# A change to a kernel

A Trainium2 kernel in raw Bass. Each change is traced through the code before it is run; then its result is given, and at the end why.

## The inputs

From the reference program:

~~~python
D_MODEL = 1024
BATCH = 1
SEQ = 256
DEPTH = 1
GRID_W = 64
CTX_LEN = 256
NORM_EPS = 1e-6
N_MOD = 6
NA_HEADS = 16
NA_HEAD_DIM = 64
NA_WIDTH = NA_HEADS * NA_HEAD_DIM
NA_KH = 8
NA_KW = 16
ROPE_BASE = 10000.0
SSD_WIDTH = 2 * D_MODEL
SSD_HEAD_DIM = 64
SSD_HEADS = SSD_WIDTH // SSD_HEAD_DIM
SSD_GROUPS = 4
SSD_STATE = 128
SSD_CONV = 5
SSD_CHUNK = 128
SSD_XBC = SSD_WIDTH + 2 * SSD_GROUPS * SSD_STATE
N_EXPERTS = 16
EXPERT_FF = 2048
EC_CAPACITY_FACTOR = 2
IN_COLS = 3 * NA_WIDTH + SSD_WIDTH + SSD_XBC + 2 * SSD_HEADS + 2 * D_MODEL
DEPTH_2 = 2
HEAD_DIM = 64
A_HEADS = 4
A_VDIM = 2 * HEAD_DIM
B_HEADS = 8
B_BRANCHES = ((128, 1), (512, 4), (2048, 16))
B_BLOCK = 128
C_HEADS = 16
C_Q_RANK = 384
C_KV_RANK = 256
C_NOPE = 64
C_ROPE = 32
C_VDIM = 64
C_SCALE = (C_NOPE + C_ROPE) ** -0.5
IDX_HEADS = 8
IDX_DIM = 64
IDX_ROPE = 32
TOPK_MAX = 256
Q_BLOCK = 128
D_FF = 4 * D_MODEL
PLE_DIM = 256
ROPE_THETA = 10000.0
EPS = 1e-6
N_EVEN = (DEPTH_2 + 1) // 2
F32 = jnp.float32
def setup_inputs(seed=0):
    out = dict(first_inputs(seed))
    for name, value in second_inputs(seed + 1).items():
        if name != "x":
            out[name + "_2"] = value
    return out
def setup_inputs(seed=0):
    import zlib
    import numpy as np
    out = dict(_drawn_inputs(seed))
    spreads = {}
    factors = {'norm_post_ffn': 3.268,
     'na_rpb': 7.136,
     'ssd_d_skip': 4.442,
     'g_cq_2': 2.743,
     'g_ckv_2': 5.435}
    for name, (base, spread) in spreads.items():
        noise = np.random.default_rng([zlib.crc32(name.encode()), seed]).standard_normal(out[name].shape)
        drawn = base * np.exp(spread * noise) if base else spread * noise
        out[name] = jnp.asarray(drawn.astype(out[name].dtype))
    for name, factor in factors.items():
        out[name] = (out[name] * factor).astype(out[name].dtype)
    return out
~~~

## The kernel

This version passes the check below. Parts that the changes do not touch are left out, as marked.

~~~python
from contextlib import ExitStack
import numpy as np
import concourse.bass as bass
from concourse import mybir
F32 = mybir.dt.float32
F32R = mybir.dt.float32r
ALU = mybir.AluOpType
ACT = mybir.ActivationFunctionType
AX = mybir.AxisListType
P = 128
L = 256
TT = L // P
D = 1024
KT = D // P
# ... lines 15 to 24 left out
NE, FF, CAP = 16, 2048, 32
# ... lines 26 to 29 left out
DFF = 4096
# ... lines 31 to 96 left out
def layouts(v):
# ... lines 98 to 138 left out
    for n, kt in (("gate", 2), ("up", 2), ("down", 4)):
# ... lines 140 to 161 left out
def build(nc, d, out):
    es = ExitStack()
    with es:
        def sb(name, shape, dt=F32):
            return es.enter_context(nc.sbuf_tensor(name, shape, dt))
        def sem(name):
            return es.enter_context(nc.semaphore(name))
# ... lines 169 to 174 left out
        def parts_in_work(name, shape, at):
            return nc.alloc_sbuf_tensor_at(name, shape, F32R, offset=work_at + 4 * at)
# ... lines 177 to 197 left out
        bank = [es.enter_context(nc.psum_tensor(f"bank{i}", [P, 512], F32)) for i in range(8)]
# ... lines 199 to 211 left out
            def take(self, *dims):
                n = int(np.prod(dims))
                v = work[:, self.at:self.at + n]
                self.at += n
                assert self.at <= self.end, self.at
                if len(dims) == 1:
                    return v
                names = "abcde"[:len(dims)]
                return v.rearrange(f"p ({' '.join(names)}) -> p {' '.join(names)}", **dict(zip(names, dims)))
        first_in, pcol_in, ctx_in = sem("first_in"), sem("pcol_in"), sem("ctx_in")
        tables_in = sem("tables_in")
        N_TABLES = 5
        x_in = sem("x_in")
        slot_full = [sem(f"slot_full{i}") for i in range(SLOTS)]
        chunk_used = sem("chunk_used")
        stage_end = sem("stage_end")
        gemm_ready, gemm_freed = sem("gemm_ready"), sem("gemm_freed")
        rows_ready = sem("rows_ready")
        dve_step, act_step, pool_step = sem("dve_step"), sem("act_step"), sem("pool_step")
        grow_in, grow_loaded = sem("grow_in"), sem("grow_loaded")
        sT_ready, ada_ready, ada_copied, ada_cols = (sem(n) for n in (
            "sT_ready", "ada_ready", "ada_copied", "ada_cols"))
        eps_pads_ready = sem("eps_pads_ready")
        gdiag_ready, grow_ready = sem("gdiag_ready"), sem("grow_ready")
        sq_done, std_done, xn_done, tr_ready = (sem(n) for n in ("sq_done", "std_done", "xn_done", "tr_ready"))
        post_squared, post_gained, post_std, x_done, norm_std, norm_done, turn_ready, hn_made = (sem(n) for n in (
            "post_squared", "post_gained", "post_std", "x_done", "norm_std", "norm_done", "turn_ready", "hn_made"))
        raw_ready, swap_ready, swap_freed, rope_done = (sem(n) for n in (
            "raw_ready", "swap_ready", "swap_freed", "rope_done"))
        bias_in = [sem(f"bias_in{i}") for i in range(BIASES)]
        att_scores, att_biased, att_exp, att_probs, att_turned, att_copied, att_out, att_stored = (sem(n) for n in (
            "att_scores", "att_biased", "att_exp", "att_probs", "att_turned", "att_copied", "att_out", "att_stored"))
        counts = {}
        def stepper(eng, s):
            def link(ins):
                counts[id(s)] = counts.get(id(s), 0) + 1
                ins.then_inc(s, 1)
                eng.wait_ge(s, counts[id(s)])
            return link
# ... lines 251 to 260 left out
        GROUP, groups = {}, 0
# ... lines 262 to 324 left out
        UPS, DOWNS = DFF // 256, DFF // 512
# ... lines 326 to 328 left out
        pp_ready, pp_taken = sem("pp_ready"), sem("pp_taken")
        def second_layer_chunks(l, w_o):
            rows_chunks(f"o{l}", w_o)
            chunk(f"pp{l}", d["w_ple_proj"][l, 0, 0], 2, D, (pp_ready, 4 * (l + 1)))
            for i in range(UPS):
                chunk(f"up{l}{i}", d["w_mlp_in"][l, 0, i], KT, 256,
                      (gemm_ready, GROUP[f"up{l}"] + 2 * i + 2), True)
# ... lines 336 to 362 left out
        hi_made, lo_made = sem("hi_made"), sem("lo_made")
# ... lines 364 to 367 left out
        def split_upper(act, name):
            c = CHUNK[name]
            act.wait_ge(slot_full[c % SLOTS], slot_count(c))
            act.copy(halves_of(name, ring_parts)[1], halves_of(name, ring)[0]).then_inc(hi_made, 1)
        def split_lower(dve, name):
            lo, hi = halves_of(name, ring_parts)
            dve.wait_ge(hi_made, SPLIT.index(name) + 1)
            dve.tensor_tensor(lo, halves_of(name, ring)[0], hi, ALU.subtract).then_inc(lo_made, 1)
        PIECE = 512
        def split_lower_pool(pool, name):
            lo, hi = halves_of(name, ring_parts)
# ... lines 379 to 381 left out
            for c in range(0, kt * n, PIECE):
                ins = pool.tensor_tensor(lo[:, c:c + PIECE], whole[:, c:c + PIECE], hi[:, c:c + PIECE], ALU.subtract)
# ... lines 384 to 388 left out
        def split_chunk(pe, name):
            _, kt, n, _ = chunks[CHUNK[name]]
            pe.wait_ge(lo_made, SPLIT.index(name) + 1)
            lo, hi = (x.rearrange("p (t n) -> p t n", t=kt) for x in halves_of(name, ring_parts))
            return hi, lo
        def product3(pe, out, a, b, start, stop):
            pe.matmul(out, a[0], b[0], start=start, stop=False)
            pe.matmul(out, a[0], b[1], start=False, stop=False)
            return pe.matmul(out, a[1], b[0], start=False, stop=stop)
# ... lines 398 to 402 left out
        def feat_groups(pe, name, blocks, rows, t0, t1, first, n_groups, ready=None):
            for i in range(n_groups):
# ... lines 405 to 409 left out
                for k in range(KT):
                    if ready is not None and i == 0:
                        ready(pe, k)
                    last = product3(pe, bank[n % 4][:, 0:t1 - t0], [x[:, k, c:c + P] for x in w], [x[:, k, t0:t1] for x in rows],
                                    k == 0, k == KT - 1)
                last.then_inc(gemm_ready, 1)
        def token_groups(pe, name, rows, tiles, first):
            for u in range(2):
                w = split_chunk(pe, f"{name}_{u}")
                for i in range(tiles):
# ... lines 420 to 422 left out
                    for k in range(4):
                        last = product3(pe, bank[n % 4][:, :], [x[:, 4 * u + k, i * P:(i + 1) * P] for x in rows], [x[:, k, :] for x in w],
# ... lines 425 to 453 left out
        def rows_product(pe, name, rows, before_last):
            for t in range(TT):
                for h in range(2):
# ... lines 457 to 461 left out
                    for k in range(KT):
                        last = pe.matmul(bank[4 + 2 * t + h][:, :], rows[:, k, t * P:(t + 1) * P], w[:, k, :], start=k == 0, stop=k == KT - 1)
                    last.then_inc(rows_ready, 1)
        def rows_product3(pe, name, rows, before_last):
            for t in range(TT):
                for h in range(2):
                    for u in range(2):
                        if t == TT - 1 and h == 1 and u == 1:
                            before_last(pe)
                        w = split_chunk(pe, f"{name}{h}{u}")
                        for k in range(4):
                            last = product3(pe, bank[4 + 2 * t + h][:, :], [x[:, 4 * u + k, t * P:(t + 1) * P] for x in rows],
                                            [x[:, k, :] for x in w], u == 0 and k == 0, u == 1 and k == 3)
                    last.then_inc(rows_ready, 1)
        MERGE, EXPERTS, ATTENTION, MLP, PLE, LATENT = range(6)
        POSTED, NORMED = [0, 1, 2, 3, 5, 6], [0, 1, 2, 4, 5]
        x_halves = [[xres[:, t, 512 * h:512 * h + 512] for h in range(2)] for t in range(TT)]
        hn = work[:, 0:KT * L].rearrange("p (k l) -> p k l", k=KT)
        hn_hi = parts_in_work("hn_hi", [P, KT, L], 0)
        xnm = work[:, KT * L:KT * L + TT * D].rearrange("p (t n) -> p t n", t=TT)
        AFTER_N = KT * L + TT * D
        hn_lo = parts_in_work("hn_lo", [P, KT, L], AFTER_N)
        def root_of_rows(act, halves, junk, c, done, squared=None, first=0):
            link = stepper(act, act_step)
            for h, (ready, n, src) in enumerate(halves):
                act.wait_ge(ready, n)
                square = act.activation(junk[h], src, ACT.Square, accum_out=small[:, c + h:c + h + 1])
                if squared is None:
                    link(square)
                else:
                    square.then_inc(squared, 1)
# ... lines 493 to 499 left out
        def norm_dve(dve, end, t):
            link = stepper(dve, dve_step)
# ... lines 502 to 531 left out
        def turned_tile(dve, end, t, mul=None, parts=False):
            link = stepper(dve, dve_step)
            for j in range(2):
# ... lines 535 to 544 left out
                link(dve.tensor_tensor(hn_hi[:, 4 * j:4 * j + 4, t * P:(t + 1) * P], src, m, ALU.mult))
                for k in range(4):
                    i = 4 * j + k
                    ins = dve.scalar_tensor_tensor(hn_lo[:, i, t * P:(t + 1) * P], src[:, k, :], mul[:, i:i + 1],
                                                   hn_hi[:, i, t * P:(t + 1) * P], ALU.mult, ALU.subtract)
# ... lines 550 to 571 left out
        def residual(dve, end, tmp, t):
            link = stepper(dve, dve_step)
# ... lines 574 to 577 left out
            for h in range(2):
                x = x_halves[t][h]
                dve.scalar_tensor_tensor(x, tmp[:, 2 * t + h, :], small[:, c:c + 1], x, ALU.mult, ALU.add).then_inc(x_done, 1)
# ... lines 581 to 601 left out
        hT_hi = parts_in_work("hT_hi", [P, KT, 2 * L], 0)
# ... lines 603 to 614 left out
        whole_made, upper_made = sem("whole_made"), sem("upper_made")
        x_taken, ctx_taken, x_made, ctx_made = sem("x_taken"), sem("ctx_taken"), sem("x_made"), sem("ctx_made")
        mul1_ready, first_halves = sem("mul1_ready"), sem("first_halves")
# ... lines 618 to 620 left out
        def first_norm(dve, i, src, xn):
            link = stepper(dve, dve_step)
# ... lines 623 to 635 left out
        def whole_rows(dve, i, k):
            dve.tensor_scalar((x_whole, c_whole)[i][:, k, :], (xT, cT)[i][:, k, :], mul1[:, i, k:k + 1],
                              (mod, modc)[i][:, k:k + 1], ALU.mult, ALU.add).then_inc(whole_made, 1)
        def lower_rows(eng, i, k, made):
            eng.wait_ge(whole_made, KT * i + k + 1)
            eng.wait_ge(upper_made, KT * i + k + 1)
            eng.tensor_tensor(hT_lo[:, k, i * L:(i + 1) * L], (x_whole, c_whole)[i][:, k, :], hT_hi[:, k, i * L:(i + 1) * L],
                              ALU.subtract).then_inc(made, 1)
        def ada_act(act):
# ... lines 645 to 653 left out
            hi, whole = halves_of("q0_0", ring_parts)[1], halves_of("q0_0", ring)[0]
            act.copy(hi[:, 0:1024], whole[:, 0:1024]).then_inc(first_halves, 1)
            act.copy(hi[:, 1024:2048], whole[:, 1024:2048]).then_inc(hi_made, 1)
# ... lines 657 to 665 left out
        def take_ctx(act, g):
            act.wait_ge(tr_ready, 4 + g + 1)
            act.copy(cT[:, 2 * g:2 * g + 2, :], bank[6 + g % 2][:, :].rearrange("p (k l) -> p k l", k=2)).then_inc(ctx_taken, 1)
# ... lines 669 to 673 left out
        def ada_pool(pool):
            lo, hi = halves_of("q0_0", ring_parts)
            whole = halves_of("q0_0", ring)[0]
            pool.wait_ge(hi_made, 1)
            for c in range(1024, 2048, PIECE):
                ins = pool.tensor_tensor(lo[:, c:c + PIECE], whole[:, c:c + PIECE], hi[:, c:c + PIECE], ALU.subtract)
# ... lines 680 to 683 left out
        def ada_set(pe, i, b, row=0):
# ... lines 685 to 687 left out
            for k in range(KT):
                j = k % 4
                last = pe.matmul(b[32 * j:32 * j + 32, :], sT[:, k, left:left + 32], w[:, k, :], start=k < 4 and row == 0, stop=k >= 4,
                                 tile_position=(0, 32 * j), skip_group_check=True)
            return last
        def ada_turn(pe, rows, b, at):
            for i in range(4):
                c = at + 2 * ADA_SET * i
                last = pe.matmul(b[:, c:c + 2 * ADA_SET], rows[:, i * P:(i + 1) * P], pick[:, :], start=True, stop=True)
# ... lines 697 to 714 left out
        def ada_dve(dve):
            link = stepper(dve, dve_step)
# ... lines 717 to 720 left out
            link(dve.tensor_reduce(pick[:, :], p4[:, 0:2 * ADA_SET, :], AX.X, ALU.add))
# ... lines 722 to 728 left out
            lo, hi = halves_of("q0_0", ring_parts)
            dve.wait_ge(first_halves, 1)
            dve.tensor_tensor(lo[:, 0:1024], halves_of("q0_0", ring)[0][:, 0:1024], hi[:, 0:1024], ALU.subtract).then_inc(lo_made, 1)
# ... lines 732 to 734 left out
            link(dve.tensor_tensor(by_block(mod[:, 0:n]), turned_cols(bank[4], 0, 0), by_block(pc("b_ada", 0, n)), ALU.add))
            dve.scalar_tensor_tensor(mul1[:, 0, :], mod[:, 8:16], 1.0, pc("pre_mix", 0, 8), ALU.add, ALU.mult).then_inc(mul1_ready, 1)
# ... lines 737 to 743 left out
            link(dve.tensor_tensor(by_block(modc[:, :]), turned_cols(bank[4], 0, 1), by_block(pc("b_ada", 0, n)), ALU.add))
            dve.scalar_tensor_tensor(mul1[:, 1, :], modc[:, 8:16], 1.0, pc("pre_mix", 0, 8), ALU.add, ALU.mult).then_inc(mul1_ready, 1)
# ... lines 746 to 751 left out
        def ada_rest_dve(dve):
            link = stepper(dve, dve_step)
# ... lines 754 to 756 left out
            for h in range(2):
                link(dve.tensor_tensor(by_block(mod[:, n0 + n * h:n0 + n * h + n]), turned_cols(bank[5], L + 2 * n * h, 0),
                                       by_block(pc("b_ada", n0 + n * h, n)), ALU.add))
            link(dve.scalar_tensor_tensor(mul2[:, :], mod[:, 32:40], 1.0, pc("pre_ffn", 0, 8), ALU.add, ALU.mult))
# ... lines 761 to 764 left out
            link(dve.tensor_reduce(router_sum, moved.rearrange("p k e -> p e k"), AX.X, ALU.add))
# ... lines 766 to 776 left out
        def grow_out(copy, eng, i):
            for h in range(2):
                eng.wait_ge(grow_ready, 2 * i + h + 1)
                copy(grow[:, 512 * h:512 * h + 512], bank[4 + h][:, :]).then_inc(grow_in, 1)
# ... lines 781 to 791 left out
        def rope_act(act, group, extra=None):
# ... lines 793 to 797 left out
            if extra is not None:
                dst, src = extra
                link = stepper(act, act_step)
                link(act.copy(dst, src))
            act.copy(raw[:, n % 2, :], gemm_bank(group)[:, 0:L]).then_inc(gemm_freed, 1)
# ... lines 803 to 809 left out
        def roped_groups(pe, name, rows, t1, swap, between, ready=None, extra={}):
            n = GROUP[name]
            for b in range(4):
                feat_groups(pe, name, b, rows, 0, t1, n + b, 1, ready if b == 0 else None)
# ... lines 814 to 819 left out
        def rope_dve(dve, cos, sin, outs):
            link = stepper(dve, dve_step)
# ... lines 822 to 829 left out
            for i, (dst, p0, p1) in enumerate(outs):
                ins = dve.tensor_tensor(dst, rp[p0:p1, 0, :], rp[p0:p1, 1, :], ALU.add)
# ... lines 832 to 878 left out
        def att_dve(dve, A, after, lam_of=None, between={}):
            link = stepper(dve, dve_step)
            n = A.units * A.parts
            def bias(i):
# ... lines 883 to 887 left out
                dve.tensor_tensor_reduce(out=A.s(i)[:, 0:w], in0=A.score_bank(i)[:, 0:w], in1=A.bias(u), scale=-A.scale, scalar=3e38,
                                         op0=ALU.add, op1=ALU.min, accum_out=stat[:, LEAST, i % SOFT:i % SOFT + 1]).then_inc(att_biased, 1)
            def probs(i):
# ... lines 891 to 898 left out
                else:
                    dve.scalar_tensor_tensor(pr, e, share, lam_of[1][:, 0:w], ALU.mult, ALU.add).then_inc(att_probs, 1)
# ... lines 901 to 919 left out
        def att_act(act, A, turned_free, between={}):
            n = A.units * A.parts
            for step in range(n + TURN):
# ... lines 923 to 932 left out
                if 0 <= i < n and i % A.parts == A.parts - 1:
# ... lines 934 to 937 left out
                    act.copy(A.turned(u), A.turned_bank(u)[:, 0:k * P].rearrange("p (k q) -> p k q", q=P)).then_inc(att_copied, 1)
# ... lines 939 to 1002 left out
        def first_queries(pe):
            x = [t[:, :, 0:L] for t in hT]
            def add(w, b, k, i, first=False, last=False):
                return pe.matmul(bank[b][:, 0:L], w[:, k, b % 2 * P:b % 2 * P + P], x[i][:, k, :], start=first, stop=last,
                                 skip_group_check=True)
            def parts(name):
                lo, hi = (v.rearrange("p (t n) -> p t n", t=KT) for v in halves_of(name, ring_parts))
                return hi, lo
            hi, lo = parts("q0_0")
            pe.wait_ge(hi_made, SPLIT.index("q0_0") + 1)
            for k in range(KT):
                pe.wait_ge(upper_made, k + 1)
                for b in (0, 1):
                    add(hi, b, k, 0, first=k == 0)
            pe.wait_ge(lo_made, SPLIT.index("q0_0") + 1)
            for k in range(KT):
                if k == KT // 2:
                    pe.wait_ge(first_halves, 2)
                for b in (0, 1):
                    add(lo, b, k, 0)
            for k in range(KT):
                pe.wait_ge(x_made, k + 1)
                for b in (0, 1):
                    last = add(hi, b, k, 1, last=k == KT - 1)
                    if k == KT - 1:
                        last.then_inc(gemm_ready, 1)
            hi, lo = parts("q0_1")
# ... lines 1030 to 1083 left out
        def first_half_act(act):
# ... lines 1085 to 1103 left out
            act.copy(ada_more[:, 0, :], bank[7][:, :]).then_inc(ada_copied, 1)
# ... lines 1105 to 1107 left out
        def take_values(act, hf):
            for i in range(4):
                g = GROUP[f"v{hf}"] + i
                act.wait_ge(gemm_ready, g + 1)
                act.copy(v_na[:, i, :], bank[g % 4][:, :]).then_inc(gemm_freed, 1)
# ... lines 1113 to 1174 left out
        def second_rest_act(act):
# ... lines 1176 to 1180 left out
            act.copy(ada_more[:, 1, :], bank[5][:, :]).then_inc(ada_copied, 1)
# ... lines 1182 to 1286 left out
        (dt_rest, dt_table, dt_ready, acs_at_ready, acs_done, dt_made, at_done, ctxw_done,
         sums_out) = (sem(n) for n in (
            "dt_rest", "dt_table", "dt_ready", "acs_at_ready", "acs_done", "dt_made", "at_done",
            "ctxw_done", "sums_out"))
        (pad_zero, conv_done, conv_silu, xt_ready, xt_done, xw_done, h0_ready, h0_done, yoff_ready, yoff_done, cb_ready,
         cb_done, seg_lowered, seg_exp, seg_done, y_ready, y_gated, y_sq, y_tot, y_std, y_norm) = (sem(n) for n in (
# ... lines 1293 to 1295 left out
        abc_in = [sem(f"abc_in{i}") for i in range(2)]
# ... lines 1297 to 1307 left out
        merged = sem("merged")
        o_gates_y_rounded, o_y_made = sem("o_gates_y_rounded"), sem("o_y_made")
# ... lines 1310 to 1314 left out
        row_turned, row_turned_act = sem("row_turned"), sem("row_turned_act")
# ... lines 1316 to 1327 left out
        def dt_rows_act(act):
            act.wait_ge(dt_made, 1)
            act.copy(dtT, bank[5][0:2 * SSD_HEADS, 0:2 * L]).then_inc(dt_table, 1)
# ... lines 1331 to 1370 left out
        def dt_exponents_dve(dve):
# ... lines 1372 to 1374 left out
            dve.tensor_tensor(dt_x, ps, heads[:, 64:128].unsqueeze(1).broadcast_to([P, 4, 64]), ALU.add).then_inc(gemm_freed, 1)
            dve.wait_ge(gemm_freed, n + 1)
            dve.scalar_tensor_tensor(dt_na, dt_x, -1.0, dt_x, ALU.mult, ALU.min).then_inc(dt_rest, 1)
        def dt_quotients_dve(dve):
            link = stepper(dve, dve_step)
            dve.wait_ge(dt_table, 3)
            dve.tensor_scalar(dt_u, dt_e, 1.0, None, ALU.add).then_inc(dt_rest, 1)
# ... lines 1382 to 1424 left out
        def pair_product(pe, g, blk):
# ... lines 1426 to 1430 left out
            for t in range(TT):
                pe.matmul(o[:, t * P:(t + 1) * P], yoff[:, t, blk * P:(blk + 1) * P], ident, start=t == 0, stop=False,
                          skip_group_check=True)
# ... lines 1434 to 1532 left out
        def ssd_act(act):
# ... lines 1534 to 1556 left out
            def take_block(g, b):
# ... lines 1558 to 1564 left out
                act.copy(cin[:, m % 2, 0:s, 2:L + 2], gemm_bank(n)[:, 0:s * L].rearrange("p (s l) -> p s l", s=s)).then_inc(gemm_freed, 1)
# ... lines 1566 to 1578 left out
            def take_b_rows(g):
                act.wait_ge(xt_ready, 5 * g + 5)
                act.wait_ge(xt_done, 5 * g + 4)
                act.copy(bst, bank[6][:, 0:2 * P].rearrange("p (t n) -> p t n", t=TT)).then_inc(xt_done, 1)
            def take_states(g):
                for dr in range(2):
                    act.wait_ge(h0_ready, 2 * g + dr + 1)
                    act.copy(h0[:, dr, :], bank[6 + dr][:, :]).then_inc(h0_done, 1)
# ... lines 1587 to 1598 left out
            def take_gate(i):
                n = GROUP["gates"] + i
                act.wait_ge(gemm_ready, n + 1)
                act.copy(gT[:, i, :], bank[n % 4][:, 0:L]).then_inc(gemm_freed, 1)
# ... lines 1603 to 1682 left out
            act.copy(oT_hi[:, :, :], oT).then_inc(o_gates_y_rounded, 1)
            for i in range(13, GATES):
                take_gate(i)
        def ssd_dve(dve):
            link = stepper(dve, dve_step)
# ... lines 1688 to 1691 left out
            def convolve(g, b):
# ... lines 1693 to 1698 left out
                link(dve.tensor_scalar(c, x[:, :, 0:L], pc("conv_w", m * CONV), pc("conv_b", m), ALU.mult, ALU.add))
                for k in range(1, CONV):
                    ins = dve.scalar_tensor_tensor(c, x[:, :, k:k + L], pc("conv_w", m * CONV + k), c, ALU.mult, ALU.add)
# ... lines 1702 to 1755 left out
            def add_carried(g):
                for dr in range(2):
                    for t in range(TT):
# ... lines 1759 to 1761 left out
                        ins = dve.tensor_tensor(yoff[:, t, :], yoff[:, t, :], yo2, ALU.add)
# ... lines 1763 to 1817 left out
            dve.tensor_tensor(oT_lo[:, :, :], oT, oT_hi[:, :, :], ALU.subtract).then_inc(o_y_made, 1)
# ... lines 1819 to 1834 left out
        def merge_pe(pe):
# ... lines 1836 to 1840 left out
            for u in range(4):
                for k in range(2):
                    w = split_chunk(pe, f"ssd_{u}{k}")
                    for b in range(2):
# ... lines 1845 to 1847 left out
                        for kk in range(KT):
                            last = product3(pe, bank[n % 4][:, 0:L], [x[:, kk, b * P:(b + 1) * P] for x in w],
# ... lines 1850 to 1859 left out
        def merge_act(act):
# ... lines 1861 to 1863 left out
            for i in range(2):
                h = slice(8 * i, 8 * i + 8)
                act.wait_ge(y_norm, 8 * i + 8)
                act.copy(yT_hi[:, h, :], yT[:, h, :]).then_inc(o_gates_y_rounded, 1)
# ... lines 1868 to 1878 left out
        def turned_row_act(act, t, j):
            act.wait_ge(turn_ready, 4 * MERGE + 2 * t + j + 1)
            act.copy(hn[:, 4 * j:4 * j + 4, t * P:(t + 1) * P], bank[2 * t + j][:, :].rearrange("p (k q) -> p k q", k=4)).then_inc(row_turned_act, 1)
        def merge_dve(dve):
            link = stepper(dve, dve_step)
# ... lines 1884 to 1886 left out
            for i in range(2):
                h = slice(8 * i, 8 * i + 8)
                dve.wait_ge(o_gates_y_rounded, i + 3)
                dve.tensor_tensor(yT_lo[:, h, :], yT[:, h, :], yT_hi[:, h, :], ALU.subtract).then_inc(o_y_made, 1)
# ... lines 1891 to 1899 left out
            for i in range(8):
# ... lines 1901 to 1904 left out
                link(dve.tensor_tensor(uT[:, i, :], uT[:, i, :], ut[:, i % 2, :], ALU.add))
                link(dve.tensor_copy(uT_hi[:, i, :], uT[:, i, :]))
                dve.tensor_tensor(uT_lo[:, i, :], uT[:, i, :], uT_hi[:, i, :], ALU.subtract).then_inc(merged, 1)
# ... lines 1908 to 1923 left out
        MORE_AT, MORE = AFTER_N, 2
        pick5 = parts_in_work("pick5", [P, TT, NE, CAP], 0)
# ... lines 1926 to 1939 left out
        xn_hi, xn_lo = parts_in_work("xn_hi", [P, TT, D], r5.at), parts_in_work("xn_lo", [P, TT, D], KT * L)
# ... lines 1941 to 1946 left out
        (logits_ready, aff_max, aff_exp, aff_done, aff_code_turned, place_pick_ready, gather_ready, gather_read,
         pgt_ready, pgt_done, pgate_done, pg_zeroed, xn_rounded, xn_split) = (sem(n) for n in (
             "logits_ready", "aff_max", "aff_exp", "aff_done", "aff_code_turned", "place_pick_ready",
             "gather_ready", "gather_read", "pgt_ready", "pgt_done", "pgate_done", "pg_zeroed", "xn_rounded", "xn_split"))
        (expert_used, gate_ready, up_ready, down_ready, xg_staged, pg_staged, gate_acted, hid_done, hid_turned, hid_copied,
         yo_done, scattered) = (sem(n) for n in (
# ... lines 1953 to 1958 left out
        def round_rows(act, t):
            act.wait_ge(norm_done, 4 * NORMED.index(MERGE) + 2 * t + 2)
            act.copy(xn_hi[:, t, :], xnm[:, t, :]).then_inc(xn_rounded, 1)
        def route_act(act):
# ... lines 1963 to 1966 left out
            grow_out(act.copy, act, 1)
        def turned_gates_act(act):
            for g in range(8):
                act.wait_ge(pgt_ready, g + 1)
                act.copy(PgT.rearrange("p e l -> p (e l)")[:, 512 * g:512 * g + 512], bank[2 + g % 2][:, :]).then_inc(pgt_done, 1)
        def route_pe(pe):
# ... lines 1973 to 1981 left out
            for j in (2, 3, 0, 1):
                if j == 0:
                    pe.wait_ge(grow_in, 4)
                pe.matmul(bank[4 + j][:, :], pg[:, 0, 0, 0:P], pg[:, 0].rearrange("p h l -> p (h l)"), start=True, stop=False, skip_group_check=True)
# ... lines 1986 to 2004 left out
        def gathered(dve, half):
            for k in range(KT):
                dve.wait_ge(gather_ready, KT * half + k + 1)
                dve.tensor_scalar(xgT[:, k, HALF * CAP * half:HALF * CAP * (half + 1)], bank[2 + k % 2][:, 0:HALF * CAP],
                                  mul2[:, k:k + 1], mod[:, 24 + k:25 + k], ALU.mult, ALU.add).then_inc(gather_read, 1)
# ... lines 2010 to 2031 left out
        def route_dve(dve):
            link = stepper(dve, dve_step)
# ... lines 2034 to 2041 left out
            def lower_rows(t):
                dve.wait_ge(xn_rounded, t + 1)
                dve.wait_ge(turn_ready, 4 * MERGE + 2 * t + 2)
                dve.tensor_tensor(xn_lo[:, t, :], xnm[:, t, :], xn_hi[:, t, :], ALU.subtract).then_inc(xn_split, 1)
# ... lines 2046 to 2062 left out
            link(dve.tensor_tensor_scan(place[0:NE, 2, :], place[0:NE, 1, :], place[0:NE, 0, :], 0.0, ALU.mult, ALU.add))
# ... lines 2064 to 2076 left out
        more_full = [sem(f"more_full{i}") for i in range(MORE)]
# ... lines 2078 to 2095 left out
        def expert_pe(pe, e, e2):
            first = type(e) is int and e == 0
            rows = xgT[:, :, 0:CAP] if first else xg[:, e2]
            if not first:
                pe.wait_ge(xg_staged, e + 1)
            for which, ready in ((0, gate_ready), (1, up_ready)):
# ... lines 2102 to 2105 left out
                for c in range(4):
# ... lines 2107 to 2111 left out
                    for k2 in range(2):
                        for n in range(4):
                            last = pe.matmul(bank[which][32 * n:32 * n + 32, :], rows[:, 2 * c + k2, :],
# ... lines 2115 to 2144 left out
            for t in range(TT):
                for half in range(2):
                    pe.matmul(bank[4 + 2 * t + half][:, :], pg[:, e2, half, t * P:(t + 1) * P], yo[:, e2, :],
                              start=False, stop=False, skip_group_check=True).then_inc(scattered, 1)
# ... lines 2149 to 2154 left out
        def expert_act(act, e, e2):
# ... lines 2156 to 2160 left out
            act.copy(hidT[:, e2, :], bank[2][:, :]).then_inc(hid_copied, 1)
            act.wait_ge(down_ready, e + 1)
            act.copy(yo[:, e2, :], bank[3][:, :]).then_inc(yo_done, 1)
# ... lines 2164 to 2192 left out
        def expert_dve_first(dve, e):
# ... lines 2194 to 2198 left out
                dve.tensor_scalar(xg[:, e], xgT[:, :, e * CAP:(e + 1) * CAP], 1.0, None, ALU.mult).then_inc(xg_staged, 1)
            dve.wait_ge(pgt_done, 1)
            for half in range(2):
                p0 = 64 * half
                dve.tensor_scalar(pg[p0:p0 + 64, e, half, :], PgT[p0:p0 + 64, e, :], 1.0, None, ALU.mult).then_inc(pg_staged, 1)
            dve.wait_ge(gate_acted, e + 2)
# ... lines 2205 to 2216 stand in the diff
        gterm = rm.take(2, 512)
        PLE_AT = WORK - 2 * L - TT * D - 512
        rm = Region(PLE_AT)
        ppl = rm.take(TT, D)
        pT = work[:, WORK - 2 * L:WORK].rearrange("p (k l) -> p k l", k=2)
        def ple_bank(i):
# ... lines 2223 to 2233 left out
                    pe.wait_ge(pp_taken, 4 * l + i - 1)
                for k in range(2):
                    last = pe.matmul(ple_bank(i)[:, :], pT[:, k, t * P:(t + 1) * P], w[:, k, 512 * h:512 * h + 512], start=k == 0, stop=k == 1)
                last.then_inc(pp_ready, 1)
        def take_ple(act, l, i):
            t, h = i // 2, i % 2
# ... lines 2240 to 2246 stand in the diff
                    n = GROUP[f"up{l}"] + 2 * i + b
                    pe.wait_ge(gemm_freed, n - 3)
                    if 2 * i + b in (0, 3):
                        pe.wait_ge(pp_taken, 4 * l + (3 if i == 0 else 4))
# ... lines 2251 to 2258 stand in the diff
                w = split_chunk(pe, f"dn{l}{i}{h}")
                for k in range(4):
                    last = product3(pe, bank[4 + 2 * t + h][:, :], [x[:, 4 * i + k, t * P:(t + 1) * P] for x in hid], [x[:, k, :] for x in w],
# ... lines 2262 to 2273 stand in the diff
                        turn_tile(pe, MLP + 3 * l, 0)
                    last = part(DOWNS - 2, h, t)
                    if t == 1:
                        last.then_inc(chunk_used, 1)
                    part(DOWNS - 1, h, t).then_inc(rows_ready, 1)
        def units_of(l):
            return [f"up{l}{i}" for i in range(UPS)] + [f"dn{l}{i}{h}" for i, h in DOWN_ORDER]
        SPLIT_EARLY = 2
        def mlp_act(act, l):
# ... lines 2283 to 2298 stand in the diff
            round_hid(2 * UPS - 1)
            for u in units[UPS + SPLIT_EARLY + 1:]:
                split_upper(act, u)
            close_act(act, MLP + 3 * l, rows_ready, [ROWS[f"dn{l}"] + j + 1 for j in range(4)], tmpm)
        def mlp_dve(dve, l):
            units = units_of(l)
# ... lines 2305 to 2320 stand in the diff
                split_lower(dve, u)
            dve.wait_ge(grow_loaded, 16 * (2 * l + 2))
            close_dve(dve, MLP + 3 * l, tmpm)
        def split_early_pool(pool, l):
            for u in units_of(l)[:SPLIT_EARLY]:
                split_lower_pool(pool, u)
        def load_grow(pool, i):
# ... lines 2328 to 2346 left out
        def ple_act(act, l):
            n = GROUP[f"ple{l}"]
            act.wait_ge(gemm_freed, n)
            for t in range(TT):
                for h in range(2):
                    act.wait_ge(gemm_ready, n + 2 * t + h + 1)
                    act.activation(gs[:, t, 512 * h:512 * h + 512], bank[(n + 2 * t + h) % 4][:, :], ACT.Sigmoid).then_inc(gemm_freed, 1)
# ... lines 2354 to 2373 stand in the diff
            pool.dma_start(pT, d["pT"][l].rearrange("(k p) n -> p k n", p=P)).then_inc(pT_in, 16)
        r6 = Region(AFTER_N + KT * L, ROPE0)
        q_ab = {t: r6.take(4, L) for t in "ab"}
        k_ab = {t: r6.take(4, L) for t in "ab"}
        v_ab = {t: r6.take(TT, 512) for t in "ab"}
        s_ab, pr_ab = r6.take(SOFT, L), r6.take(AHEAD, L)
        PT_a, PT_b = r6.take(2, TT, P), r6.take(3, TT, L)
# ... lines 2381 to 2384 left out
        lam_sub_sum, lam_sub_root, av_ready, av_stored, sub_done, sub_ready, sub_out = (sem(n) for n in (
# ... lines 2386 to 2393 left out
        def ab_proj_pe(pe):
            for t in "ab":
                for m in "qk":
                    roped_groups(pe, t + m, (hn_hi, hn_lo), L, "swap32", lambda: None, halves_turned(EXPERTS) if t + m == "aq" else None)
                token_groups(pe, t + "v", (hn_hi, hn_lo), TT, GROUP[t + "v"])
# ... lines 2399 to 2401 left out
        def ab_proj_act(act):
            split_upper(act, "ak_0")
            for t in "ab":
# ... lines 2405 to 2409 left out
                for i in range(TT):
                    n = GROUP[t + "v"] + i
                    act.wait_ge(gemm_ready, n + 1)
                    act.copy(v_ab[t][:, i, :], bank[n % 4][:, :]).then_inc(gemm_freed, 1)
# ... lines 2414 to 2417 left out
        def ab_proj_dve(dve):
            link = stepper(dve, dve_step)
# ... lines 2420 to 2434 left out
            for i in range(2):
                dve.tensor_tensor_reduce(out=oA[:, i, 0:HD], in0=hv[:, 2 * i, :], in1=hv[:, 2 * i + 1, :], scale=1.0, scalar=0.0,
                                         op0=ALU.mult, op1=ALU.add, accum_out=lam[:, i:i + 1]).then_inc(lam_sub_sum, 1)
            dve.wait_ge(lam_sub_root, 1)
            link(dve.tensor_tensor(lam[:, 4:5], lam[:, 2:3], lam[:, 3:4], ALU.subtract))
            link(dve.tensor_scalar(lam[:, 5:6], lam[:, 4:5], -1.0, -LAM_INIT, ALU.mult, ALU.add))
# ... lines 2441 to 2490 left out
        def ab_att_dve(dve):
            link = stepper(dve, dve_step)
# ... lines 2493 to 2499 left out
            dve.tensor_reduce(sub[:, 0, :], oA2, AX.X, ALU.add).then_inc(lam_sub_sum, 1)
# ... lines 2501 to 2514 left out
        r9 = Region(AFTER_N)
# ... lines 2516 to 2536 left out
        q_rotated, sel_done = sem("q_rotated"), sem("sel_done")
        (c_std, c_norm, c_rot, ct_ready, ct_out, ix_ready, ix_relu, ix_added) = (sem(n) for n in (
# ... lines 2539 to 2601 left out
        def c_act(act):
            link = stepper(act, act_step)
# ... lines 2604 to 2610 left out
            for i, (c, t) in enumerate(((1, 0), (0, 0), (0, 1), (1, 1))):
# ... lines 2612 to 2614 left out
                act.copy(cct[:, t, 512 * c:512 * c + w], bank[n % 4][:, 0:w]).then_inc(gemm_freed, 1)
# ... lines 2616 to 2621 left out
            for b in range(C_HEADS // 2):
                n = GROUP["uk"] + b
                act.wait_ge(gemm_ready, n + 1)
                link(act.copy(k_c[0:64, 2 * b, :], bank[n % 4][0:64, 0:L]))
                act.copy(k_c[64:128, 2 * b + 1, :], bank[n % 4][64:128, 0:L]).then_inc(gemm_freed, 1)
            for n in range(2 * IDX_HEADS):
# ... lines 2628 to 2631 left out
                act.activation(relu[:, n % 2, 0:w], bank[4 + n % 2][:, 0:w], ACT.Relu).then_inc(ix_relu, 1)
            for i in range(4):
# ... lines 2634 to 2636 left out
                act.copy(v_c[:, t, 512 * h:512 * h + 512], bank[n % 4][:, :]).then_inc(gemm_freed, 1)
            for h in range(C_HEADS):
                n = GROUP["uq"] + h
                act.wait_ge(gemm_ready, n + 1)
                act.copy(q_c[:, h, :], bank[n % 4][:, 0:L]).then_inc(gemm_freed, 1)
# ... lines 2642 to 2649 left out
        def c_dve(dve):
            link = stepper(dve, dve_step)
# ... lines 2652 to 2668 left out
            def rotate_keys(t):
# ... lines 2670 to 2676 left out
                link(dve.tensor_tensor(rot[:, 0, t, :], rot[:, 0, t, :], rot[:, 1, t, :], ALU.add))
# ... lines 2678 to 2709 left out
            for qt in range(TT):
                w = causal_w(qt)
                a, m = acc[:, qt, 0:w], mask_of(0, qt)
                for h in range(IDX_HEADS):
                    n = IDX_HEADS * qt + h
                    dve.wait_ge(ix_relu, n + 1)
                    dve.scalar_tensor_tensor(a, relu[:, n % 2, 0:w], wi[:, qt, h:h + 1], m if h == 0 else a, ALU.mult, ALU.add).then_inc(ix_added, 1)
                    dve.wait_ge(ix_added, n + 1)
            for qt in range(TT):
# ... lines 2719 to 2724 left out
                link(dve.tensor_tensor(bsel[:, qt, 0:w], a, m, ALU.add))
# ... lines 2726 to 2729 left out
        out_in = sem("out_in")
# ... lines 2731 to 2895 left out
~~~

## The check

Each version is built for the chip and then run in the instruction-level simulator with its race detector on. The run must end, and the outputs must be finite and agree with the reference within bounds. A version can fail by a data race, a semaphore race, a deadlock, NaN or inf, wrong values, a read of memory that it has not written, or a refusal by the build. The simulator fills memory that was never written with NaN and refuses most reads of bytes that still belong to an earlier tile.

## Change 1, to the kernel above

~~~diff
--- before.py
+++ after.py
@@ -2205,12 +2205,14 @@
             dve.wait_ge(up_ready, e + 1)
             dve.tensor_tensor(hid[:, e, :], bank[1][:, :], sg[:, e, :], ALU.mult).then_inc(hid_done, 1)
         tab_in, pT_in = sem("tab_in"), sem("pT_in")
-        hid_relu, hid_squared, hid_rounded = sem("hid_relu"), sem("hid_squared"), sem("hid_rounded")
+        hid_crossed, hid_squared, hid_rounded, hid_made = sem("hid_crossed"), sem("hid_squared"), sem("hid_rounded"), sem("hid_made")
         HID = AFTER_N + KT * L
         hid_hi = parts_in_work("hid_hi", [P, DFF // P, L], HID)
         hid_lo = parts_in_work("hid_lo", [P, DFF // P, L], HID + DFF // P * L)
         rm = Region(HID + 2 * DFF // P * L)
-        hid_r = rm.take(2, L)
+        HID_BUFS = 4
+        hid_s = rm.take(HID_BUFS, L)
+        hn_parts = parts_in_work("hn_parts", [P, 2, AFTER_N // L, L], 0)
         tmpm = xnm.rearrange("p t (h n) -> p (t h) n", h=2)
         rm = Region(AFTER_N)
         gs = rm.take(TT, D)
@@ -2240,7 +2242,6 @@
             act.wait_ge(pp_ready, 4 * l + i + 1)
             act.copy(ppl[:, t, 512 * h:512 * h + 512], ple_bank(i)[:, :]).then_inc(pp_taken, 1)
         def mlp_pe(pe, l):
-            rows = hn_hi, hn_lo
             for i in range(UPS):
                 w = split_chunk(pe, f"up{l}{i}")
                 for b in range(2):
@@ -2251,8 +2252,10 @@
                     for k in range(KT):
                         if i == 0 and b == 0 and k % 4 == 0:
                             wait_turned(pe, (ATTENTION, LATENT)[l], 3 + k // 4)
-                        last = product3(pe, bank[n % 4][:, 0:L], [x[:, k, b * P:(b + 1) * P] for x in w], [x[:, k, :] for x in rows],
-                                        k == 0, k == KT - 1)
+                        hi, lo = (x[:, k, b * P:(b + 1) * P] for x in w)
+                        pe.matmul(bank[n % 4][:, :].rearrange("p (i l) -> p i l", i=2), hi, hn_parts[:, :, k, :],
+                                  start=k == 0, stop=False, skip_group_check=True)
+                        last = pe.matmul(bank[n % 4][:, 0:L], lo, hn_hi[:, k, :], start=False, stop=k == KT - 1, skip_group_check=True)
                     last.then_inc(gemm_ready, 1)
             hid = hid_hi, hid_lo
             def part(i, h, t):
@@ -2262,12 +2265,12 @@
                                     i == 0 and k == 0, i == DOWNS - 1 and k == 3)
                 return last
             for i in range(DOWNS - 2):
-                pe.wait_ge(gemm_freed, GROUP[f"up{l}"] + 4 * i + 4)
+                pe.wait_ge(hid_made, 2 * UPS * l + 4 * i + 4)
                 for h in range(2):
                     for t in range(TT):
                         last = part(i, h, t)
                     last.then_inc(chunk_used, 1)
-            pe.wait_ge(gemm_freed, GROUP[f"up{l}"] + 2 * UPS)
+            pe.wait_ge(hid_made, 2 * UPS * (l + 1))
             for t in range(TT):
                 for h in range(2):
                     if t == 1 and h == 1:
@@ -2283,16 +2286,15 @@
             units = units_of(l)
             split_upper(act, units[SPLIT_EARLY])
             def round_hid(m):
-                n = GROUP[f"up{l}"] + m
-                act.wait_ge(hid_squared, 32 * l + m + 1)
-                act.copy(hid_hi[:, m, :], bank[n % 4][:, 0:L]).then_inc(hid_rounded, 1)
+                act.wait_ge(hid_squared, 2 * UPS * l + m + 1)
+                act.copy(hid_hi[:, m, :], hid_s[:, m % HID_BUFS, :]).then_inc(hid_rounded, 1)
             for i in range(UPS):
                 for m in (2 * i, 2 * i + 1):
                     n = GROUP[f"up{l}"] + m
                     act.wait_ge(gemm_ready, n + 1)
-                    if m >= 2:
-                        act.wait_ge(hid_squared, 32 * l + m - 1)
-                    act.activation(hid_r[:, m % 2, :], bank[n % 4][:, 0:L], ACT.Relu).then_inc(hid_relu, 1)
+                    if m >= HID_BUFS:
+                        act.wait_ge(hid_made, 2 * UPS * l + m - HID_BUFS + 1)
+                    act.copy(hid_s[:, m % HID_BUFS, :], bank[n % 4][:, L:2 * L]).then_inc(hid_crossed, 1)
                     if m >= 1:
                         round_hid(m - 1)
                 split_upper(act, units[i + SPLIT_EARLY + 1])
@@ -2305,16 +2307,18 @@
             dve.wait_ge(lo_made, SPLIT.index(units[SPLIT_EARLY]))
             split_lower(dve, units[SPLIT_EARLY])
             def lower_hid(m):
-                n = GROUP[f"up{l}"] + m
-                dve.wait_ge(hid_rounded, 32 * l + m + 1)
-                dve.tensor_tensor(hid_lo[:, m, :], bank[n % 4][:, 0:L], hid_hi[:, m, :], ALU.subtract).then_inc(gemm_freed, 1)
+                dve.wait_ge(hid_rounded, 2 * UPS * l + m + 1)
+                dve.tensor_tensor(hid_lo[:, m, :], hid_s[:, m % HID_BUFS, :], hid_hi[:, m, :], ALU.subtract).then_inc(hid_made, 1)
             for i in range(UPS):
                 for m in (2 * i, 2 * i + 1):
-                    b = bank[(GROUP[f"up{l}"] + m) % 4][:, 0:L]
-                    dve.wait_ge(hid_relu, 32 * l + m + 1)
-                    dve.tensor_tensor(b, b, hid_r[:, m % 2, :], ALU.mult).then_inc(hid_squared, 1)
+                    n = GROUP[f"up{l}"] + m
+                    s = hid_s[:, m % HID_BUFS, :]
+                    dve.wait_ge(hid_crossed, 2 * UPS * l + m + 1)
+                    dve.tensor_tensor(s, s, bank[n % 4][:, 0:L], ALU.add).then_inc(gemm_freed, 1)
                     if m >= 1:
                         lower_hid(m - 1)
+                    dve.wait_ge(gemm_freed, n + 1)
+                    dve.scalar_tensor_tensor(s, s, 0.0, s, ALU.max, ALU.mult).then_inc(hid_squared, 1)
                 split_lower(dve, units[i + SPLIT_EARLY + 1])
             lower_hid(2 * UPS - 1)
             for u in units[UPS + SPLIT_EARLY + 1:]:
@@ -2354,20 +2358,19 @@
                 if l == 0:
                     norm_act(act, PLE, t)
         def ple_dve(dve, l):
+            link = stepper(dve, dve_step)
             for t in range(TT):
                 for h in range(2):
                     n = GROUP[f"ple{l}"] + 2 * t + h
                     dve.wait_ge(gemm_freed, n + 1)
                     dve.wait_ge(pp_taken, 4 * l + 4)
-                    dve.tensor_tensor(gterm[:, h, :], ppl[:, t, 512 * h:512 * h + 512], gs[:, t, 512 * h:512 * h + 512], ALU.mult).then_inc(gate_put, 1)
-                    dve.wait_ge(gate_put, 4 * l + 2 * t + h + 1)
+                    link(dve.tensor_tensor(gterm[:, h, :], ppl[:, t, 512 * h:512 * h + 512], gs[:, t, 512 * h:512 * h + 512], ALU.mult))
                     x = x_halves[t][h]
                     dve.tensor_tensor(x, x, gterm[:, h, :], ALU.add).then_inc(x_done, 1)
                 dve.wait_ge(x_done, 4 * (PLE + 3 * l) + 2 * t + 2)
                 if l == 0:
                     norm_dve(dve, PLE, t)
                     turned_tile(dve, PLE, t, pc("mix_pre2", 8, 8))
-        gate_put = sem("gate_put")
         def ple_pool(pool, l):
             if l:
                 pool.wait_ge(pp_ready, 4 * l)
~~~

### Trace

1. The diff, in order.
- Semaphores: `hid_relu` becomes `hid_crossed`; `hid_made` is new.
- `hid_r` (2 by L) becomes `hid_s` (4 by L). `hn_parts`, [P, 2, 16, 256] F32R at word 0 of work, is new.
- `mlp_pe`: three matmuls per k become two; one writes 512 columns of `bank[n % 4]`, one writes columns 0:256.
- `mlp_pe` down part: two waits move from `gemm_freed` to `hid_made`.
- `mlp_act`: copies bank columns 256:512 to `hid_s`, later rounds `hid_s` to `hid_hi`.
- `mlp_dve`: adds bank columns 0:256 into `hid_s`, squares in place, subtracts to `hid_lo`.
- `ple_dve`: `gate_put` is replaced by `link` on `dve_step`.

2. Does `hn_parts` name the right bytes? AFTER_N = 8*256 + 2*1024 = 4096, so its third dim is 4096//256 = 16 and part 1 starts at word 4096. `hn_hi` starts at 0 and `hn_lo` at AFTER_N = 4096. Index (0, k) is word 256k and (1, k) is 4096 + 256k. At k = 7 these are 1792 and 5888, the last rows of the two tensors. Entries 8 to 15 would cover `xnm` and are never read. All steps stay within a partition row. The writers are the F32R writes to `hn_hi` and `hn_lo` in `turned_tile`. The F32R type is the same under both names, and `wait_turned` at k = 0 and k = 4 still precedes the first reads; the old product also needed both parts at those points.

3. Is the matmul legal and its sum right? The output, split as (2, 256), is 512 fp32, exactly one 2 KiB bank. For k = 0 the first matmul has `start=True` and covers the whole bank, so both halves are overwritten. The Trainium skill's PSUM page says `first_mm` clears the bits over that bank and the matmul then sets those it writes. The second, on columns 0:256 with `start=False`, adds onto w_hi*h_hi. For k = 3 and 7 both have `start=False` and accumulate. The left half ends as hi*hi + lo*hi, the right as hi*lo; together they are the three old products. The right half never gets `stop`; the same page says `last_mm` has no effect, and `skip_group_check=True` is given on both.

4. Who else could use columns 256:512 of banks 0 to 3? `ple_bank` products use full banks; `pe.wait_ge(pp_taken, ...)` at m = 0 and m = 3 stands. Reuse after four groups is held by `pe.wait_ge(gemm_freed, n - 3)`. The increment now sits on the DVE add, which follows `dve.wait_ge(hid_crossed, 2 * UPS * l + m + 1)`, so ACT has finished reading the right half and DVE the left before the bank is free. ACT and DVE never read the bank together. `round_hid` and `lower_hid` no longer touch it, so freeing it early loses nothing.

5. Are the `hid_s` slots safe? UPS = 16, so 32 units per layer. Unit 0 of layer 0: ACT writes slot 0, `hid_crossed` = 1; DVE adds, `gemm_freed` = n + 1; DVE waits for that, then squares, `hid_squared` = 1; ACT rounds, `hid_rounded` = 1; DVE subtracts, `hid_made` = 1. Unit 4 on ACT waits `hid_made` >= 4 - 4 + 1 = 1, so slot 0's last reader is done. Unit 17 waits 14, the made count of unit 13 in slot 1. Unit 31 waits 28, unit 27. In layer 1, units 0 to 3 have no such wait, but `gemm_ready` for layer 1 comes after layer 0's down product, which waited `hid_made` >= 32. In these units each semaphore has one incrementing engine and counts in unit order.

6. Is the same-engine read after write covered? The square reads what the add wrote; `dve.wait_ge(gemm_freed, n + 1)` stands between. All earlier groups must be freed for that count, so the wait means the add has completed. max(s, 0) * s is relu squared, the old value. The add has one PSUM input and the square none; both outputs are fp32 SBUF.

7. Can the queues block? ACT order: copy 0, copy 1, round 0, split, copy 2, round 1, copy 3, round 2, split. DVE order: add 0, square 0, add 1, lower 0, square 1, split, add 2, lower 1, square 2. Round 1 needs square 1, which needs lower 0, which needs round 0, already ahead of it on ACT. Copy 4 needs lower 0, done in DVE trip 1. Trip 31: copy 31 needs lower 27, from trip 28; round 30 needs square 30; lower 30 needs round 30; square 31, then round 31 and lower 31 after the loops. No cycle appears. The weight splits keep their places.

8. Down product: for i = 0 PE waits 4, for i = 5 waits 24, before the tail 32. Chunk i reads hidden blocks 4i to 4i+3. Each count is set by the subtract that follows the rounding, so both parts are written. `ple_act` still waits `gemm_freed` >= n, now reached earlier, but its writes also wait for PLE `gemm_ready`, issued after the down matmuls on PE. MATMULs complete in program order by the skill's TensorE page, so `gs` over `hn_lo` is safe.

9. `ple_dve`: `link` increments `dve_step` and waits for its own count, the order `gate_put` gave. `norm_dve` uses the same stepper in between, and the counts follow emission order. `x_done` and the rest are untouched. No printed line still names `gate_put` or `hid_relu`. The semaphore count is unchanged: two names added, two removed.

10. Space: HID = 6144, so `hid_s` starts at 6144 + 16384 = 22528 and ends at 23552 instead of 23040, a growth of 2 KiB per partition. `take` asserts the region's end. `ppl`, at WORK - 3072, may be live during the MLP; whether it lies above 23552 depends on WORK, which is left out, so the total cannot be formed.

11. The riskiest new access is ACT's overwrite of a `hid_s` slot after four units, closed by `act.wait_ge(hid_made, 2 * UPS * l + m - HID_BUFS + 1)`. What remains open is the unprinted WORK beside the 512 extra words. Nothing printed leads to a failure, so the forecast is a pass.

Verdict before the run: it passes the check (chance of passing: 79 in 100).

### Result

The version read memory that it had not written, or went out of bounds.

~~~text
RuntimeError: Attempt to read data for sbuf tensor hn_parts_64 (id: 41) accessed memory that's potentially conflicting with
  - hn_hi_51 (line 176, 
~~~

## Trying a fix

The message refuses a read through `hn_parts_64` (id 41) because its bytes still belong to `hn_hi_51`; `line 176` stands in the `hn_hi_51` entry, and the list is cut after it. `turned_tile` writes `hn_hi` and `hn_lo`, while the new first matmul of `mlp_pe` reads words 256k and 4096 + 256k through `hn_parts`. The addresses agree, so step 2's arithmetic holds, but `parts_in_work` allocates a separate tensor at each call and nothing writes through the third name. The added `hn_parts` allocation set this off. A repair must give writers and readers one tensor. Making `hn_hi` and `hn_lo` views of `hn_parts` does so for every user, where renaming single writers would strand the other readers. `hid_s` is written and read only through `work`.

~~~diff
--- before.py
+++ after.py
@@ -478,8 +478,8 @@
         x_halves = [[xres[:, t, 512 * h:512 * h + 512] for h in range(2)] for t in range(TT)]
         hn = work[:, 0:KT * L].rearrange("p (k l) -> p k l", k=KT)
-        hn_hi = parts_in_work("hn_hi", [P, KT, L], 0)
         xnm = work[:, KT * L:KT * L + TT * D].rearrange("p (t n) -> p t n", t=TT)
         AFTER_N = KT * L + TT * D
-        hn_lo = parts_in_work("hn_lo", [P, KT, L], AFTER_N)
+        hn_parts = parts_in_work("hn_parts", [P, 2, AFTER_N // L, L], 0)
+        hn_hi, hn_lo = hn_parts[:, 0, 0:KT, :], hn_parts[:, 1, 0:KT, :]
         def root_of_rows(act, halves, junk, c, done, squared=None, first=0):
             link = stepper(act, act_step)
@@ -2213,5 +2213,4 @@
         HID_BUFS = 4
         hid_s = rm.take(HID_BUFS, L)
-        hn_parts = parts_in_work("hn_parts", [P, 2, AFTER_N // L, L], 0)
         tmpm = xnm.rearrange("p t (h n) -> p (t h) n", h=2)
         rm = Region(AFTER_N)
~~~

Both views keep their shape [P, 8, 256], F32R type and start words 0 and 4096, so every write and read of the two parts now goes through one tensor and no count changes. The risks are a left-out line that needs a tensor rather than a view, a check that also counts the `xnm` bytes between the two blocks of the wide read, and the still unprinted WORK beside the larger `hid_s`. A pass is more likely than not. Chance of passing: 75 in 100.

The patched version passed the check.

The run confirms that one owner for both parts satisfies the check and that the wide read across the `xnm` words is accepted; the patched version was not run on a chip. The patch only quiets the check: addresses, waits and instructions stay as they were, and neither overlap nor any part of the change is given up. Another place to mend is the writers in `turned_tile`, if every other user followed. The two hunks were tested only together.

## Why change 1 failed

The rule is one of the check above: the simulator refuses most reads of bytes that still belong to another tensor. Before the change `product3` read the two parts under the names that `turned_tile` writes, which kept these lines within the rule.

By the code's offsets a chip would read the same intended bytes, after the same `wait_turned`, so only the checker objects to this read; the version was not run on a chip.

The trace in hindsight. Step 2 failed. It asked "Does `hn_parts` name the right bytes?", found the addresses equal, named the writers as "the F32R writes to `hn_hi` and `hn_lo`", and closed on "The F32R type is the same under both names". It assumed that equal address and dtype suffice, although the stated check refuses most reads of bytes that belong to another tile. Its aside that entries 8 to 15 would cover `xnm` holds for part 0 only: in part 1 they span words 6144 to 8191, the start of `hid_hi`. They are never read, so this slip did not decide the run.

Setting the writer's name against the reader's name gives the refusal before any run. By contrast, `hid_hi` and `hid_lo`, also made by `parts_in_work`, are written under the names that read them.

Step 11 ranked the `hid_s` slot reuse as the riskiest access and so passed over the one read that had no writer under its name; its "Nothing printed leads to a failure" was false. Steps 4, 5 and 7, on bank reuse, slot reuse and queue order, hold, and the patched version keeps the `hid_s` pipeline they describe unchanged.

To carry over. When a change allocates a second tensor over live bytes so as to read them in another shape, check that the bytes it reads were last written through that tensor or a view of it, since in this simulator a matching address and dtype are not enough.
